# A change to a kernel

A Trainium2 kernel in raw Bass. Each change is traced through the code before it is run; then its result is given, and at the end why.

## The inputs

From the reference program:

~~~python
D_MODEL = 1024
BATCH = 1
SEQ = 256
DEPTH = 2
HEAD_DIM = 64
MOBA_HEADS = 8
SWA_HEADS = 8
SWA_KV_HEADS = 2
MOBA_WIDTH = MOBA_HEADS * HEAD_DIM
SWA_WIDTH = SWA_HEADS * HEAD_DIM
SWA_KV_WIDTH = SWA_KV_HEADS * HEAD_DIM
MIX_WIDTH = MOBA_WIDTH + SWA_WIDTH
IN_WIDTH = 3 * MOBA_WIDTH + SWA_WIDTH + 2 * SWA_KV_WIDTH
MOBA_BLOCK = 256
MOBA_TOPK = 3
MOBA_Q_CHUNK = 32
SWA_WINDOW = 128
D_FF = -(-8 * D_MODEL // (3 * 256)) * 256
ROPE_THETA = 10000.0
EPS = 1e-6
NEG_INF = -1e30
SPLIT_OFFSETS = [MOBA_WIDTH, 2 * MOBA_WIDTH, 3 * MOBA_WIDTH,
                 3 * MOBA_WIDTH + SWA_WIDTH, 3 * MOBA_WIDTH + SWA_WIDTH + SWA_KV_WIDTH]
kernel_name = "hymba_moba_swa_sink_sandwich_trunk"
_drawn_inputs = setup_inputs
def setup_inputs(seed: int = 0) -> dict:
    key = jax.random.key(seed)
    ks = jax.random.split(key, 16)
    f32 = jnp.float32
    def nrm(k, shape, scale):
        return jax.random.normal(k, shape, f32) * scale
    def gain(k, width):
        return 1.0 + 0.05 * jax.random.normal(k, (DEPTH, width), f32)
    return {
        "x": jax.random.normal(ks[0], (BATCH, SEQ, D_MODEL), f32),
        "w_in": nrm(ks[1], (DEPTH, D_MODEL, IN_WIDTH), D_MODEL ** -0.5),
        "b_in": nrm(ks[2], (DEPTH, IN_WIDTH), 0.02),
        "w_out": nrm(ks[3], (DEPTH, MIX_WIDTH, D_MODEL), MIX_WIDTH ** -0.5),
        "g_attn_pre": gain(ks[4], D_MODEL),
        "g_attn_post": gain(ks[5], D_MODEL),
        "g_moba_out": gain(ks[6], MOBA_WIDTH),
        "g_swa_out": gain(ks[7], SWA_WIDTH),
        "attn_sinks": nrm(ks[8], (DEPTH, SWA_HEADS), 0.5),
        "g_ffn_pre": gain(ks[9], D_MODEL),
        "g_ffn_post": gain(ks[10], D_MODEL),
        "w_gate": nrm(ks[11], (DEPTH, D_MODEL, D_FF), D_MODEL ** -0.5),
        "w_up": nrm(ks[12], (DEPTH, D_MODEL, D_FF), D_MODEL ** -0.5),
        "w_down": nrm(ks[13], (DEPTH, D_FF, D_MODEL), D_FF ** -0.5),
    }
def setup_inputs(seed=0):
    import zlib
    import numpy as np
    out = dict(_drawn_inputs(seed))
    spreads = {}
    factors = {'attn_sinks': 3.348}
    for name, (base, spread) in spreads.items():
        noise = np.random.default_rng([zlib.crc32(name.encode()), seed]).standard_normal(out[name].shape)
        drawn = base * np.exp(spread * noise) if base else spread * noise
        out[name] = __import__('jax').numpy.asarray(drawn.astype(out[name].dtype))
    for name, factor in factors.items():
        out[name] = (out[name] * factor).astype(out[name].dtype)
    return out
~~~

## The kernel

This version passes the check below. Parts that the changes do not touch are left out, as marked.

~~~python
from contextlib import ExitStack
import concourse.bass as bass
from concourse import mybir
F32 = mybir.dt.float32
F32R = mybir.dt.float32r
BF16 = mybir.dt.bfloat16
ACT = mybir.ActivationFunctionType
ALU = mybir.AluOpType
AX = mybir.AxisListType
P = 128
D = 1024
T = 2
SEQ = P * T
HEAD = 64
HEADS = 8
GROUP = HEADS * HEAD
KV = 2 * HEAD
IN = 4 * GROUP + 2 * KV
FF = 2816
BANK = 512
SCALE = HEAD ** -0.5
EPS = 1e-6
NEG = -1e30
MOBA, SWA = 0, 1
BLOCK = 2048
BLOCKS = [("in", 0, 8, 3 * GROUP + GROUP, 256)]
for col in (3 * GROUP, GROUP, 0, 2 * GROUP):
    BLOCKS += [("in", k, 4, col, BANK) for k in (0, 4)]
FIRST_OUT = len(BLOCKS)
BLOCKS += [("out", k, 4, col, BANK) for k in (4, 0) for col in (0, BANK)]
FIRST_FFN = len(BLOCKS)
FFN_CHUNKS = -(-FF // BANK)
# ... lines 33 to 35 left out
FIRST_DOWN = len(BLOCKS)
KF = FF // P
KF_OWN = 20
BLOCKS += [("down", k, 2, 0, D) for k in range(0, KF, 2)]
NB = len(BLOCKS)
PROJ_COLS = [(4 * GROUP, 256), (3 * GROUP, BANK), (GROUP, BANK), (0, BANK), (2 * GROUP, BANK)]
RAW = 3
SLOTS = 4
SKIP_AT = 38
def slot(b, slots=SLOTS):
    return b % slots if b < SKIP_AT else (b - NB) % slots
def before(b, slots=SLOTS):
    c = b - 1
    while slot(c % NB, slots) != slot(b, slots):
        c -= 1
    return c
def freed_by(b):
    needs = [max(before(x) for x in range(c + 1)) for c in range(NB)]
    return [c for c in range(NB) if needs[c] == b]
def completes(b, t):
    m, k0, nk, col, n = BLOCKS[b]
    if m == "down":
        return [("down", t, c) for c in range(2)] if k0 + nk == KF else []
    if m == "out":
        return [("out", t, col // BANK)] if k0 == 0 else []
    if k0 + nk < D // P:
        return []
    return [("proj", (b + 1) // 2, t)] if m == "in" else [(m, col // BANK, t)]
ROUNDS = [(0, (0, 1, 2, 3)), (1, (0, 1)), (1, (2, 3))]
class Order:
    def __init__(self, names):
        self.names = list(names)
        self.at = {n: i for i, n in enumerate(self.names)}
        self.n = len(self.names)
        self.said = 0
    def tick(self, name):
        assert self.names[self.said % self.n] == name, (self.names[self.said % self.n], name)
        self.said += 1
    def before(self, L, name):
        return L * self.n + self.at[name]
    def done(self, L, name):
        return L * self.n + self.at[name] + 1
HOLDS = [[] for _ in range(8)]
for ci in range(5):
    for t in range(T):
        HOLDS[2 - 2 * t + ci % 2].append(("proj", ci, t))
for c in range(2):
    HOLDS[2 + c].append(("out", 0, c))
    HOLDS[c].append(("out", 1, c))
for c in range(FFN_CHUNKS):
    for t in range(T):
        HOLDS[2 - 2 * t].append(("gate", c, t))
# ... lines 88 to 101 left out
BANK_OF = {name: b for b in range(8) for name in HOLDS[b]}
def trunk(nc, x_in, b_in, g_attn_pre, g_attn_post, g_moba, g_swa, sinks_in,
          g_ffn_pre, g_ffn_post, w_blocks, cos_in, sin_in, xT_first_in, xT_second_in, out):
    depth = b_in.shape[0]
    with ExitStack() as ctx:
        def sb(name, shape, dt=F32):
            return ctx.enter_context(nc.sbuf_tensor(name, shape, dt))
        def sem(name):
            return ctx.enter_context(nc.semaphore(name))
# ... lines 111 to 132 left out
        still = work[:, 9, :].bitcast(BF16)
# ... lines 134 to 156 left out
        bank = [ctx.enter_context(nc.psum_tensor(f"bank{b}", [P, BANK], F32)) for b in range(8)]
# ... lines 158 to 184 left out
        rstd_x_ready = sem("rstd_x_ready")
        squares_y = sem("squares_y")
        rstd_y_ready = sem("rstd_y_ready")
        rotated = sem("rotated")
        max_ready = sem("max_ready")
        sink_arg_ready = sem("sink_arg_ready")
        sink_exp_ready = sem("sink_exp_ready")
        probsT_used = sem("probsT_used")
        o_ready = sem("o_ready")
        rstd_o_ready = sem("rstd_o_ready")
        o_scaled = sem("o_scaled")
        eps_added = sem("eps_added")
        half_ready = sem("half_ready")
        squares_ready = [sem(f"squares_ready{t}") for t in range(T)]
        crossed_in = [sem(f"crossed_in{t}") for t in range(T)]
        f_hi_ready = sem("f_hi_ready")
        f_lo_ready = sem("f_lo_ready")
        pool_step = sem("pool_step")
        dve_step = sem("dve_step")
        HELD = [Order(names) for names in HOLDS]
        RAW_IN = [Order([b for b in range(NB) if slot(b, RAW) == n]) for n in range(RAW)]
        USED = Order([b for b in range(NB) if not completes(b, T - 1)])
        tiles = [(ph, t) for ph in range(2) for t in range(T)]
        X_READY, ROWS, SQ_X, R_X, R_Y = (Order(tiles) for _ in range(5))
        SQ_Y = Order([(ph, t, c) for ph, t in tiles for c in range(2)])
        groups = [(SWA, 0), (SWA, 1), (MOBA, 0), (MOBA, 1)]
        O_READY, R_O, O_SCALED = (Order(groups) for _ in range(3))
        later = [(1, 1), (2, 0), (2, 1), (3, 0), (3, 1)]
        turns = [[(0, 0), (0, 1), (1, 0)] + later, [(0, 0), (1, 0), (0, 1)] + later]
        def turned(L, key):
            return len(turns[0]) * L + turns[min(L, 1)].index(key) + 1
        rounds = [(g, r) for g in (SWA, MOBA) for r in range(3)]
        MAX = Order(rounds)
        PV = Order([(g, r, j) for g, r in rounds for j in range(2) if r == 1 or j == 0])
        SINK_ARG, SINK_EXP = Order([0, 1]), Order([0, 1])
        HIT = Order([("ht", 0, 0, 0), ("ht", 0, 0, 1), ("ht", 0, 1, 0), ("ht", 0, 1, 1), ("mix", SWA, 0),
                     ("mix", SWA, 1), ("mix", MOBA, 0), ("mix", MOBA, 1), ("ht", 1, 0, 0), ("ht", 1, 0, 1),
                     ("ht", 1, 1, 0), ("ht", 1, 1, 1)])
        F_PARTS = Order([(c, t) for c in range(FFN_CHUNKS) for t in range(T)])
        def transposed(name):
            if name[0] == "ht":
                return actT, 4 * name[3], 4, name[2]
            if name[0] == "mix":
                return actT, 4 * name[1], 4, name[2]
            if 4 * name[1] < KF_OWN:
                return fT, 4 * name[1], 4, name[2]
            return actT, 4 * name[1] - KF_OWN, KF - 4 * name[1], name[2]
        def f_blocks(c):
            return min(4, KF - 4 * c)
        def f_count(L, c):
            return L * FFN_CHUNKS + c + 1
        def f_view(c, t):
            return crossed[t][:, 0:f_blocks(c) * P].rearrange("p (i k b) -> p k i b", i=4, b=32)
        def f_part(s, c, t):
            dst, k, nk, _ = transposed(("ft", c, t))
            return dst[s][:, k:k + nk, tokens(t)].rearrange("p k (i b) -> p k i b", b=32)
        def tokens(t):
            return slice(t * P, (t + 1) * P)
        def broadcast(row, width):
            return row.rearrange("(a n) -> a n", a=1).broadcast_to([P, width])
        block = ctx.enter_context(nc.Block())
        @block.sync
        def _(sp):
            def place_free(sem, count):
                sp.wait_ge(sem, count)
                sp.sem_inc(places_free, 1)
            def load_block(L, b, wait=True):
                r = slot(b, RAW)
                if wait:
                    place_free(lo_ready, L * NB + before(b, RAW) + 1)
                sp.dma_start(raw[:, r, :], w_blocks[L, b]).then_inc(raw_in[r], 16)
            def load_bias(L, ci):
                col, n = PROJ_COLS[ci]
                sp.dma_start(bias[:, ci % 2, 0:n], broadcast(b_in[L, col:col + n], n)).then_inc(bias_in[ci % 2], 16)
            def load_sinks(L):
                sp.dma_start(sinks[:].rearrange("p j i -> p (j i)"), broadcast(sinks_in[L], HEADS)
                             ).then_inc(sinks_loaded, 16)
            def projected(L, ci, t):
                name = ("proj", ci, t)
                place_free(drained[BANK_OF[name]], HELD[BANK_OF[name]].done(L, name) + 1)
            def exchange(L, c, t):
                place_free(squares_ready[t], f_count(L, c))
                if L or c:
                    place_free(f_lo_ready, F_PARTS.before(L, (c, t)) - 1)
                n = 32 * f_blocks(c)
                for i in range(4):
                    for j in range(4):
                        sp.dma_start(work[32 * j:32 * j + 32, 4 + t, i * n:(i + 1) * n],
                                     work[32 * i:32 * i + 32, 2 + t, j * n:(j + 1) * n]).then_inc(crossed_in[t], 16)
            def load_first(half):
                part = slice(half * BLOCK // 2, (half + 1) * BLOCK // 2)
                sp.dma_start(raw[:, 0, part], w_blocks[0, 0, :, part]).then_inc(raw_in[0] if half else first_half_in, 16)
            load_first(0)
            load_first(1)
            load_block(0, 1, wait=False)
            load_block(0, 2, wait=False)
            load_bias(0, 0)
            sp.dma_start(cos[:], cos_in.rearrange("(t p) n -> p t n", p=P)).then_inc(tables_in, 16)
            sp.dma_start(sin[:], sin_in.rearrange("(t p) n -> p t n", p=P)).then_inc(tables_in, 16)
            sp.dma_start(x[:, 0, :], x_in[0, 0:P, :]).then_inc(x_in_done[0], 16)
            sp.dma_start(x[:, 1, :], x_in[0, P:SEQ, :]).then_inc(x_in_done[1], 16)
            load_block(0, 3)
            load_sinks(0)
            load_bias(0, 1)
            for L in range(depth):
                for b in range(RAW + 1, NB):
                    load_block(L, b)
                    if b == 6:
                        place_free(rows_ready, ROWS.done(L, (0, 1)))
                        sp.dma_start(gain_a[:, 0:GROUP], broadcast(g_moba[L], GROUP)).then_inc(gain_a_in, 16)
                        sp.dma_start(gain_a[:, GROUP:D], broadcast(g_swa[L], GROUP)).then_inc(gain_a_in, 16)
                        sp.dma_start(gain_b[:], broadcast(g_attn_post[L], D)).then_inc(gain_b_in, 16)
                    if b == 7:
                        projected(L, 0, 1)
                        load_bias(L, 2)
                    if b == 9:
                        projected(L, 1, 1)
                        load_bias(L, 3)
                    if b == 11:
                        projected(L, 2, 1)
                        load_bias(L, 4)
                    if b == 15:
                        projected(L, 4, 1)
                        sp.dma_start(gain_ffn, broadcast(g_ffn_pre[L], D)).then_inc(gain_ffn_in, 16)
                    for c in range(FFN_CHUNKS):
                        if b == FIRST_FFN + 4 * c + (8 if c == FFN_CHUNKS - 1 else 10):
                            for t in range(T):
                                exchange(L, c, t)
                    if b == 24:
                        place_free(x_ready, X_READY.done(L, (0, 1)))
                        sp.dma_start(gain_b[:], broadcast(g_ffn_post[L], D)).then_inc(gain_b_in, 16)
                if L < depth - 1:
                    following = L + 1
                    place_free(rows_ready, ROWS.done(L, (1, 1)))
                    sp.dma_start(gain_a[:], broadcast(g_attn_pre[following], D)).then_inc(gain_a_in, 16)
                    load_bias(following, 0)
                    load_bias(following, 1)
                    load_sinks(following)
                    for b in range(RAW + 1):
                        load_block(following, b)
            sp.wait_ge(x_ready, X_READY.done(depth - 1, (1, 0)))
            sp.dma_start(out[0, tokens(0), :], x[:, 0, :]).then_inc(out_done, 16)
            for c in range(2):
                sp.wait_ge(half_ready, c + 1)
                cols = slice(c * BANK, (c + 1) * BANK)
                sp.dma_start(out[0, tokens(1), cols], x[:, 1, cols]).then_inc(out_done, 16)
            sp.wait_ge(out_done, 16 * 3)
        @block.gpsimd
        def _(pool):
            for b in range(8):
                pool.sem_inc(drained[b], 1)
            pool.sem_inc(block_used, USED.n)
            for t in range(T):
                for half in range(2):
                    b = BANK_OF["ht", 0, t, half]
                    HELD[b].tick(("ht", 0, t, half))
                    pool.sem_inc(full[b], 1)
                    pool.sem_inc(drained[b], 1)
                    HIT.tick(("ht", 0, t, half))
                    pool.sem_inc(hiT_ready, 1)
                ROWS.tick((0, t))
                pool.sem_inc(rows_ready, 1)
            nc.gpsimd.memset(ident[:], 0.0).then_inc(const_ready, 1)
            nc.gpsimd.memset(masks[:], 0.0).then_inc(const_ready, 1)
            nc.gpsimd.memset(minus_half, -0.5).then_inc(const_ready, 1)
            nc.gpsimd.memset(eps, EPS).then_inc(const_ready, 1)
            pool.wait_ge(const_ready, 4)
            nc.gpsimd.affine_select(out=ident[:], in_=ident[:], compare_op=ALU.not_equal, fill=1.0, base=0,
                                    pattern=[[-1, P]], channel_multiplier=1).then_inc(const_ready, 1)
            for n in (1, 3):
                nc.gpsimd.affine_select(out=masks[:, n, :], in_=masks[:, n, :], compare_op=ALU.is_ge, fill=NEG,
                                        base=0, pattern=[[-1, P]], channel_multiplier=1).then_inc(const_ready, 1)
            nc.gpsimd.affine_select(out=masks[:, 2, :], in_=masks[:, 2, :], compare_op=ALU.is_gt, fill=NEG,
                                    base=0, pattern=[[1, P]], channel_multiplier=-1).then_inc(const_ready, 1)
            PER_LAYER = 12
            n_step = [0]
            def link(L, ins):
                n_step[0] += 1
                ins.then_inc(pool_step, 1)
                pool.wait_ge(pool_step, n_step[0])
            def rms_x(L, ph, t):
                pool.wait_ge(squares_x, SQ_X.done(L, (ph, t)))
                nc.gpsimd.tensor_tensor(ss_x[:, t:t + 1], ss_x[:, t:t + 1], eps, ALU.add).then_inc(eps_added, 1)
                pool.wait_ge(eps_added, R_X.done(L, (ph, t)))
                nc.gpsimd.tensor_tensor(rstd_x[:, t:t + 1], ss_x[:, t:t + 1], minus_half, ALU.pow
                                        ).then_inc(rstd_x_ready, 1)
                R_X.tick((ph, t))
            def rms_y(L, ph, t):
                pool.wait_ge(squares_y, SQ_Y.done(L, (ph, t, 0)))
                link(L, nc.gpsimd.tensor_tensor(ss_y[:, t, 0:1], ss_y[:, t, 0:1], eps, ALU.add))
                pool.wait_ge(squares_y, SQ_Y.done(L, (ph, t, 1)))
                link(L, nc.gpsimd.tensor_tensor(ss_y[:, t, 0:1], ss_y[:, t, 0:1], ss_y[:, t, 1:2], ALU.add))
                nc.gpsimd.tensor_tensor(rstd_y[:, t:t + 1], ss_y[:, t, 0:1], minus_half, ALU.pow
                                        ).then_inc(rstd_y_ready, 1)
                R_Y.tick((ph, t))
            def rms_o(L, g, t):
                b = BANK_OF["pv", g, t]
                pool.wait_ge(drained[b], HELD[b].done(L, ("pv", g, t)) + 1)
                link(L, nc.gpsimd.tensor_tensor(ss_o[:, t:t + 1], ss_o[:, t:t + 1], eps, ALU.add))
                nc.gpsimd.tensor_tensor(rstd_o[:, t:t + 1], ss_o[:, t:t + 1], minus_half, ALU.pow
                                        ).then_inc(rstd_o_ready, 1)
                R_O.tick((g, t))
            pool.wait_ge(const_ready, 8)
            rms_x(0, 0, 0)
            rms_x(0, 0, 1)
            for L in range(depth):
                rms_o(L, SWA, 0)
                rms_o(L, SWA, 1)
# ... lines 393 to 406 left out
        def _(act):
            def hi(L, b, wait=True):
                r = slot(b, RAW)
                act.wait_ge(raw_in[r], RAW_IN[r].done(L, b) * 16)
                last = before(b)
                if last < 0 and completes(last % NB, T - 1):
                    pass
                elif completes(last % NB, T - 1):
                    name = completes(last, T - 1)[-1]
                    act.wait_ge(full[BANK_OF[name]], HELD[BANK_OF[name]].done(L, name))
                elif wait:
                    act.wait_ge(block_used, USED.done(L, last % NB) + (USED.n if last >= 0 else 0))
                nc.scalar.activation(w["h"][:, slot(b), :], raw[:, r, :], ACT.Copy).then_inc(hi_ready, 1)
            def hi_early(half):
                act.wait_ge(raw_in[0] if half else first_half_in, 16)
                part = slice(half * BLOCK // 2, (half + 1) * BLOCK // 2)
                nc.scalar.activation(w["h"][:, 0, part], raw[:, 0, part], ACT.Copy
                                     ).then_inc(hi_ready if half else hi_half, 1)
            def hiT_early(t, half):
                if half == 0:
                    act.wait_ge(xT_in_done[t], 16)
                for k in range(4 * half, 4 * half + 4):
                    nc.scalar.activation(actT["h"][:, k, tokens(t)], xT[t][:, k, :], ACT.Copy, scale=gT[:, k:k + 1]
                                         ).then_inc(hiT_first[t], 1)
            def after(L, b):
                for c in freed_by(b):
                    hi(L, c)
            def hiT(L, name):
                b = BANK_OF[name]
                dst, k, nk, t = transposed(name)
                act.wait_ge(full[b], HELD[b].done(L, name))
                nc.scalar.activation(dst["h"][:, k:k + nk, tokens(t)],
                                     bank[b][:, 0:nk * P].rearrange("p (k n) -> p k n", k=nk), ACT.Copy
                                     ).then_inc(hiT_ready, 1)
                HIT.tick(name)
            def hi_f(L, c, t):
                act.wait_ge(crossed_in[t], 256 * f_count(L, c))
                nc.scalar.activation(f_part("h", c, t), f_view(c, t), ACT.Copy).then_inc(f_hi_ready, 1)
                F_PARTS.tick((c, t))
            def sum_x(L, ph, t):
                into = junk[ph][t] if (L, ph) != (0, 0) else work[:, t, :].bitcast(BF16)
                nc.scalar.activation(into, x[:, t, :], ACT.Square, scale=D ** -0.5,
                                     accum_out=ss_x[:, t:t + 1]).then_inc(squares_x, 1)
                SQ_X.tick((ph, t))
            def sum_y(L, ph, t, halves=(0, 1)):
                for c in halves:
                    name = ("down" if ph else "out", t, c)
                    b = BANK_OF[name]
                    act.wait_ge(full[b], HELD[b].done(L, name))
                    nc.scalar.activation(y[t][:, c, :], bank[b][:], ACT.Square, scale=D ** -0.5,
                                         accum_out=ss_y[:, t, c:c + 1]).then_inc(squares_y, 1)
                    SQ_Y.tick((ph, t, c))
            def keep_qk(L, ci, t):
                b = BANK_OF["qk", ci, t]
                act.wait_ge(full[b], HELD[b].done(L, ("qk", ci, t)))
                dst = (kT[SWA], qT[SWA], kT[MOBA], qT[MOBA])[ci]
                n = dst.shape[1]
                nc.scalar.activation(dst[:, :, tokens(t)], bank[b][:, 0:n * P].rearrange("p (i n) -> p i n", i=n),
                                     ACT.Copy).then_inc(drained[b], 1)
# ... lines 466 to 479 left out
            def keep_probsT(L, g, r):
                for j in range(2):
                    act.wait_ge(full[4 + j], HELD[4 + j].done(L, ("pt", g, r, j)))
                    if (g, r) != (SWA, 0):
                        pg, pr = rounds[rounds.index((g, r)) - 1]
                        if j == 0 or pr == 1:
                            act.wait_ge(probsT_used, PV.done(L, (pg, pr, j)))
                        else:
                            act.wait_ge(full[7], HELD[7].done(L, ("pv", pg, ROUNDS[pr][0])))
                    nc.scalar.activation(probsT[:, j, :], bank[4 + j][:], ACT.Copy).then_inc(drained[4 + j], 1)
            def sink_exps(L, t):
                act.wait_ge(sink_arg_ready, SINK_ARG.done(L, t))
                nc.scalar.activation(sink_exp[:], sink_exp[:], ACT.Exp).then_inc(sink_exp_ready, 1)
                SINK_EXP.tick(t)
            def sum_o(L, g, t):
                b = BANK_OF["pv", g, t]
                act.wait_ge(o_ready, O_READY.done(L, (g, t)))
                nc.scalar.activation(bank[b][:], o[t], ACT.Square, scale=GROUP ** -0.5, accum_out=ss_o[:, t:t + 1]
                                     ).then_inc(drained[b], 1)
            def silus(L, c, t):
                n = min(BANK, FF - c * BANK)
                b = BANK_OF["gate", c, t]
                act.wait_ge(full[b], HELD[b].done(L, ("gate", c, t)))
                if c == 0:
                    act.wait_ge(rstd_x_ready, R_X.done(L, (1, t)))
                else:
                    bu = BANK_OF["up", c - 1, t]
                    act.wait_ge(drained[bu], HELD[bu].done(L, ("up", c - 1, t)) + 1)
                nc.scalar.activation(silu[t][:, 0:n], bank[b][:, 0:n], ACT.Silu, scale=rstd_x[:, t:t + 1]
                                     ).then_inc(drained[b], 1)
# ... lines 510 to 520 left out
            sum_x(0, 0, 0)
            act.wait_ge(x_in_done[1], 16)
            sum_x(0, 0, 1)
            hi(0, 3)
            for L in range(depth):
                if L == 0:
                    after(L, 0)
                    keep_qk(L, 0, 0)
                    keep_qk(L, 1, 0)
                    after(L, 1)
                    after(L, 2)
                else:
                    hiT(L, ("ht", 0, 1, 0))
                    hiT(L, ("ht", 0, 1, 1))
                    keep_qk(L, 0, 0)
                    keep_qk(L, 1, 0)
                    after(L, 0)
                    after(L, 1)
                    after(L, 2)
                exps(L, SWA, 0)
                sink_exps(L, 0)
                keep_qk(L, 0, 1)
                keep_probsT(L, SWA, 0)
                after(L, 3)
                keep_qk(L, 1, 1)
                after(L, 4)
                exps(L, SWA, 1)
                sum_o(L, SWA, 0)
                keep_probsT(L, SWA, 1)
                keep_qk(L, 2, 0)
                exps(L, SWA, 2)
                sink_exps(L, 1)
                keep_qk(L, 2, 1)
                keep_probsT(L, SWA, 2)
                after(L, 5)
                after(L, 6)
                keep_qk(L, 3, 0)
                sum_o(L, SWA, 1)
                keep_qk(L, 3, 1)
                exps(L, MOBA, 0)
                hiT(L, ("mix", SWA, 0))
                keep_probsT(L, MOBA, 0)
                after(L, 7)
                exps(L, MOBA, 1)
                hiT(L, ("mix", SWA, 1))
                sum_o(L, MOBA, 0)
                keep_probsT(L, MOBA, 1)
                after(L, 8)
                hiT(L, ("mix", MOBA, 0))
                exps(L, MOBA, 2)
                keep_probsT(L, MOBA, 2)
                sum_o(L, MOBA, 1)
                sum_y(L, 0, 0)
                after(L, 9)
                hiT(L, ("mix", MOBA, 1))
                act.wait_ge(x_ready, X_READY.done(L, (0, 0)))
                sum_x(L, 1, 0)
                after(L, 10)
                hiT(L, ("ht", 1, 0, 0))
                hiT(L, ("ht", 1, 0, 1))
                sum_y(L, 0, 1, (0,))
                after(L, 11)
                sum_y(L, 0, 1, (1,))
                after(L, 12)
                act.wait_ge(x_ready, X_READY.done(L, (0, 1)))
                sum_x(L, 1, 1)
                hiT(L, ("ht", 1, 1, 0))
                hiT(L, ("ht", 1, 1, 1))
                silus(L, 0, 0)
                after(L, 13)
                after(L, 14)
                silus(L, 0, 1)
                after(L, 15)
                after(L, 16)
                for c in range(1, FFN_CHUNKS):
                    b = FIRST_FFN + 4 * c
                    after(L, b)
                    silus(L, c, 0)
                    silus(L, c, 1)
                    after(L, b + 1)
                    hi_f(L, c - 1, 0)
                    hi_f(L, c - 1, 1)
                    for q in range(2, 2 if c == FFN_CHUNKS - 1 else 4):
                        after(L, b + q)
                for b in range(FIRST_DOWN, NB - 4):
                    after(L, b)
                    if b == FIRST_DOWN + 2:
                        hi_f(L, FFN_CHUNKS - 1, 0)
                        hi_f(L, FFN_CHUNKS - 1, 1)
                sum_y(L, 1, 0)
                if L < depth - 1:
                    hi(L + 1, 0)
                    act.wait_ge(x_ready, X_READY.done(L, (1, 0)))
                    sum_x(L + 1, 0, 0)
                    hiT(L + 1, ("ht", 0, 0, 0))
                    hiT(L + 1, ("ht", 0, 0, 1))
                    hi(L + 1, 1)
                    hi(L + 1, 2)
                sum_y(L, 1, 1)
                if L < depth - 1:
                    hi(L + 1, 3)
                    act.wait_ge(x_ready, X_READY.done(L, (1, 1)))
                    sum_x(L + 1, 0, 1)
        @block.vector
        def _(dve):
            PER_LAYER = 20
            n_step = [0]
            def link(L, ins):
                n_step[0] += 1
                ins.then_inc(dve_step, 1)
                dve.wait_ge(dve_step, n_step[0])
            def lo(L, b):
                dve.wait_ge(hi_ready, L * NB + b + 1)
                nc.vector.tensor_tensor(w["l"][:, slot(b), :], raw[:, slot(b, RAW), :],
                                        w["h"][:, slot(b), :].bitcast(F32), ALU.subtract).then_inc(lo_ready, 1)
            def after(L, b):
                for c in freed_by(b):
                    lo(L, c)
            def lo_early(half):
                dve.wait_ge(hi_ready if half else hi_half, 1)
                part = slice(half * BLOCK // 2, (half + 1) * BLOCK // 2)
                nc.vector.tensor_tensor(w["l"][:, 0, part], raw[:, 0, part], w["h"][:, 0, part].bitcast(F32),
                                        ALU.subtract).then_inc(lo_ready if half else lo_half, 1)
            def loT_early(t, half):
                for k in range(4 * half, 4 * half + 4):
                    dve.wait_ge(hiT_first[t], k + 1)
                    nc.vector.scalar_tensor_tensor(actT["l"][:, k, tokens(t)], xT[t][:, k, :], gT[:, k:k + 1],
                                                   actT["h"][:, k, tokens(t)].bitcast(F32), ALU.mult, ALU.subtract
                                                   ).then_inc(loT_first[t], 1)
            def loT(L, name):
                b = BANK_OF[name]
                dst, k, nk, t = transposed(name)
                dve.wait_ge(hiT_ready, HIT.done(L, name))
                nc.vector.tensor_tensor(dst["l"][:, k:k + nk, tokens(t)],
                                        bank[b][:, 0:nk * P].rearrange("p (k n) -> p k n", k=nk),
                                        dst["h"][:, k:k + nk, tokens(t)].bitcast(F32), ALU.subtract
                                        ).then_inc(drained[b], 1)
            def scale_rows(L, ph, t):
                if ph == 0:
                    dve.wait_ge(gain_a_in, L * 3 * 16)
                else:
                    dve.wait_ge(gain_ffn_in, (L + 1) * 16)
                gain = gain_ffn if ph else gain_a[:]
                nc.vector.tensor_tensor(y[t].rearrange("p a n -> p (a n)"), x[:, t, :], gain, ALU.mult
                                        ).then_inc(rows_ready, 1)
                ROWS.tick((ph, t))
            def project(L, ci, t):
                b = BANK_OF["proj", ci, t]
                n = PROJ_COLS[ci][1]
                if t == 0:
                    dve.wait_ge(bias_in[ci % 2], (L * (3 - ci % 2) + ci // 2 + 1) * 16)
                if ci == 0:
                    dve.wait_ge(rstd_x_ready, R_X.done(L, (0, t)))
                dve.wait_ge(full[b], HELD[b].done(L, ("proj", ci, t)))
                dst = v[MOBA][:, t, :] if ci == 4 else stage
                if ci < 4 and (L, ci, t) != (0, 0, 0):
                    dve.wait_ge(rotated, turned(L, (ci, t)) - 1)
                if ci == 0:
                    n = KV
                    nc.vector.scalar_tensor_tensor(v[SWA][:, t, :], bank[b][:, KV:2 * KV], rstd_x[:, t:t + 1],
                                                   bias[:, 0, KV:2 * KV], ALU.mult, ALU.add)
                nc.vector.scalar_tensor_tensor(dst[:, 0:n], bank[b][:, 0:n], rstd_x[:, t:t + 1],
                                               bias[:, ci % 2, 0:n], ALU.mult, ALU.add).then_inc(drained[b], 1)
                if ci < 4:
                    rotate(L, ci, t, n)
            def rotate(L, ci, t, n):
                half = HEAD // 2
                heads = n // HEAD
                b = BANK_OF["proj", ci, t]
# ... lines 690 to 750 left out
            def scale_o(L, g, t):
                if (g, t) == (SWA, 0):
                    dve.wait_ge(gain_a_in, (L * 3 + 2) * 16)
                dve.wait_ge(rstd_o_ready, R_O.done(L, (g, t)))
                nc.vector.scalar_tensor_tensor(o[t], o[t], rstd_o[:, t:t + 1], gain_a[:, g * GROUP:(g + 1) * GROUP],
                                               ALU.mult, ALU.mult).then_inc(o_scaled, 1)
                O_SCALED.tick((g, t))
            def scale_y(L, ph, t):
                for c in range(2):
                    name = ("down" if ph else "out", t, c)
                    b = BANK_OF[name]
                    if (t, c) == (0, 0):
                        dve.wait_ge(gain_b_in, (L * 2 + ph + 1) * 16)
                    dve.wait_ge(squares_y, SQ_Y.done(L, (ph, t, c)))
                    nc.vector.tensor_tensor(y[t][:, c, :], bank[b][:], gain_b[:, c * BANK:(c + 1) * BANK], ALU.mult
                                            ).then_inc(drained[b], 1)
            def update_x(L, ph, t):
                b = BANK_OF["down" if ph else "out", t, 1]
                dve.wait_ge(drained[b], HELD[b].done(L, ("down" if ph else "out", t, 1)) + 1)
                dve.wait_ge(rstd_y_ready, R_Y.done(L, (ph, t)))
                nc.vector.scalar_tensor_tensor(x[:, t, :], y[t].rearrange("p a n -> p (a n)"), rstd_y[:, t:t + 1],
                                               x[:, t, :], ALU.mult, ALU.add).then_inc(x_ready, 1)
                X_READY.tick((ph, t))
            def finish_x():
                name = ("down", 1, 1)
                b = BANK_OF[name]
                dve.wait_ge(drained[b], HELD[b].done(depth - 1, name) + 1)
                dve.wait_ge(rstd_y_ready, R_Y.done(depth - 1, (1, 1)))
                for c in range(2):
                    cols = slice(c * BANK, (c + 1) * BANK)
                    nc.vector.scalar_tensor_tensor(x[:, 1, cols], y[1][:, c, :], rstd_y[:, 1:2], x[:, 1, cols],
                                                   ALU.mult, ALU.add).then_inc(half_ready, 1)
            def swiglu(L, c, t):
                n = min(BANK, FF - c * BANK)
                b = BANK_OF["up", c, t]
                dve.wait_ge(full[b], HELD[b].done(L, ("up", c, t)))
                bg = BANK_OF["gate", c, t]
                dve.wait_ge(drained[bg], HELD[bg].done(L, ("gate", c, t)) + 1)
                if c:
                    dve.wait_ge(squares_ready[t], f_count(L, c - 1))
                nc.vector.scalar_tensor_tensor(f[t][:, 0:n], bank[b][:, 0:n], rstd_x[:, t:t + 1], silu[t][:, 0:n],
                                               ALU.mult, ALU.mult).then_inc(drained[b], 1)
            def squares_f(L, c, t):
                b = BANK_OF["up", c, t]
                n = P * f_blocks(c)
                dve.wait_ge(drained[b], HELD[b].done(L, ("up", c, t)) + 1)
                if L or c:
                    dve.wait_ge(crossed_in[t], 256 * (f_count(L, c) - 1))
                nc.vector.transpose(squares[t][:, 0:n].rearrange("p (j k b) -> p j k b", j=4, b=32),
                                    f[t][:, 0:n].rearrange("p (k j b) -> p j k b", j=4, b=32)
                                    ).then_inc(squares_ready[t], 1)
            def lo_f(L, c, t):
                dve.wait_ge(f_hi_ready, F_PARTS.done(L, (c, t)))
                nc.vector.tensor_tensor(f_part("l", c, t), f_view(c, t), f_part("h", c, t).bitcast(F32), ALU.subtract
                                        ).then_inc(f_lo_ready, 1)
            nc.vector.memset(still, 0.0).then_inc(still_ready, 1)
            dve.wait_ge(xT_in_done[0], 16)
# ... lines 808 to 816 left out
            for L in range(depth):
# ... lines 818 to 824 left out
                    project(L, 1, 1)
                    after(L, 1)
                    after(L, 2)
                    normalise(L, SWA, 0)
                    maxima(L, SWA, 1)
                    project(L, 2, 0)
                else:
                    project(L, 0, 0)
                    lo(L, 3)
                    loT(L, ("ht", 0, 1, 0))
                    loT(L, ("ht", 0, 1, 1))
                    project(L, 1, 0)
                    project(L, 0, 1)
                    after(L, 0)
                    after(L, 1)
                    maxima(L, SWA, 0)
                    project(L, 1, 1)
                    project(L, 2, 0)
                    after(L, 2)
                    normalise(L, SWA, 0)
                    maxima(L, SWA, 1)
                project(L, 2, 1)
                if L:
                    after(L, 3)
                project(L, 3, 0)
                maxima(L, SWA, 2)
                if L == 0:
                    after(L, 3)
                scale_o(L, SWA, 0)
                after(L, 4)
                project(L, 3, 1)
                normalise(L, SWA, 1)
                after(L, 5)
                maxima(L, MOBA, 0)
                project(L, 4, 0)
                scale_o(L, SWA, 1)
                loT(L, ("mix", SWA, 0))
                after(L, 6)
                after(L, 7)
                normalise(L, MOBA, 0)
                maxima(L, MOBA, 1)
                project(L, 4, 1)
                loT(L, ("mix", SWA, 1))
                scale_o(L, MOBA, 0)
                after(L, 8)
                loT(L, ("mix", MOBA, 0))
                maxima(L, MOBA, 2)
                normalise(L, MOBA, 1)
                scale_y(L, 0, 0)
                scale_o(L, MOBA, 1)
                update_x(L, 0, 0)
                loT(L, ("mix", MOBA, 1))
                dve.wait_ge(x_ready, X_READY.done(L, (0, 0)))
                scale_rows(L, 1, 0)
                after(L, 9)
                loT(L, ("ht", 1, 0, 0))
                loT(L, ("ht", 1, 0, 1))
                after(L, 10)
                after(L, 11)
                scale_y(L, 0, 1)
                update_x(L, 0, 1)
                dve.wait_ge(x_ready, X_READY.done(L, (0, 1)))
                scale_rows(L, 1, 1)
                after(L, 12)
                loT(L, ("ht", 1, 1, 0))
                loT(L, ("ht", 1, 1, 1))
                after(L, 13)
                after(L, 14)
                swiglu(L, 0, 0)
                after(L, 15)
                squares_f(L, 0, 0)
                swiglu(L, 0, 1)
                after(L, 16)
                squares_f(L, 0, 1)
                for c in range(1, FFN_CHUNKS):
                    b = FIRST_FFN + 4 * c
                    end = b + (1 if c == FFN_CHUNKS - 1 else 3)
                    after(L, b)
                    for q in range(b + 1, end):
                        after(L, q)
                        if q == b + 1:
                            lo_f(L, c - 1, 0)
                            lo_f(L, c - 1, 1)
                    if c == FFN_CHUNKS - 1:
                        lo_f(L, c - 1, 0)
                        lo_f(L, c - 1, 1)
                    swiglu(L, c, 0)
                    swiglu(L, c, 1)
                    squares_f(L, c, 0)
                    after(L, end)
                    squares_f(L, c, 1)
                for b in range(FIRST_DOWN, NB - 4):
                    after(L, b)
                    if b == FIRST_DOWN + 2:
                        lo_f(L, FFN_CHUNKS - 1, 0)
                        lo_f(L, FFN_CHUNKS - 1, 1)
                scale_y(L, 1, 0)
                update_x(L, 1, 0)
                if L < depth - 1:
                    dve.wait_ge(x_ready, X_READY.done(L, (1, 0)))
                    scale_rows(L + 1, 0, 0)
                    lo(L + 1, 0)
                    loT(L + 1, ("ht", 0, 0, 0))
                    loT(L + 1, ("ht", 0, 0, 1))
                    lo(L + 1, 1)
                    lo(L + 1, 2)
                scale_y(L, 1, 1)
                if L == depth - 1:
                    finish_x()
                else:
                    update_x(L, 1, 1)
                    dve.wait_ge(x_ready, X_READY.done(L, (1, 1)))
                    scale_rows(L + 1, 0, 1)
                assert n_step[0] == (L + 1) * PER_LAYER, n_step
        @block.tensor
        def _(pe):
            def claim(L, name):
                b = BANK_OF[name]
                HELD[b].tick(name)
                pe.wait_ge(drained[b], HELD[b].before(L, name) + 1)
                return bank[b]
            def landed(L, name):
                b = BANK_OF[name]
                pe.wait_ge(drained[b], HELD[b].done(L, name) + 1)
            def multiply(L, t, b, halves=(0, 1)):
                m, k0, nk, col, n = BLOCKS[b]
                first = k0 == (4 if m == "out" else 0)
                final = completes(b, t)
                if m == "in":
                    names = [("proj", (b + 1) // 2, t)]
                elif m == "down":
                    names = [("down", t, c) for c in range(2)]
                elif m == "out":
                    names = [("out", t, col // BANK)]
                else:
                    names = [(m, col // BANK, t)]
                if halves[0] == 0:
                    if t == 0:
                        pe.wait_ge(lo_ready, L * NB + b + 1)
                    if first:
                        for name in names:
                            claim(L, name)
                left, at = (fT, k0) if m == "down" else (actT, k0)
                if m == "down" and k0 >= KF_OWN:
                    left, at = actT, k0 - KF_OWN
                n = min(n, BANK)
                right = {s: w[s][:, slot(b), :].rearrange("p (k n) -> p k n", k=nk) for s in "hl"}
                steps = [(k, s, r, name) for k in range(halves[0] * nk // 2, (halves[-1] + 1) * nk // 2)
                         for s, r in (("h", "h"), ("h", "l"), ("l", "h")) for name in names]
                if final:
                    steps.sort(key=lambda step: names.index(step[3]))
                for k, s, r, name in steps:
                    c = name[2] if m == "down" else 0
                    ins = nc.tensor.matmul(bank[BANK_OF[name]][:, 0:n], left[s][:, at + k, tokens(t)],
                                           right[r][:, k, c * BANK:c * BANK + n],
                                           start=first and k == 0 and (s, r) == ("h", "h"),
                                           stop=name in final and k == nk - 1 and (s, r) == ("l", "h"))
                    if name in final and k == nk - 1 and (s, r) == ("l", "h"):
                        ins.then_inc(full[BANK_OF[name]], 1)
                if t == T - 1 and halves[-1] == 1 and not final:
                    ins.then_inc(block_used, 1)
                    USED.tick(b)
            def early(b, t, half, *parts, last=False):
                name = ("proj", b, t)
                nk, n = BLOCKS[b][2], BLOCKS[b][4]
                ks = range(half * nk // 2, (half + 1) * nk // 2) if b == 0 else range(nk)
                right = {s: w[s][:, b, :].rearrange("p (k n) -> p k n", k=nk) for s in "hl"}
                for s, r in parts:
                    pe.wait_ge(lo_half if r == "l" and (b, half) == (0, 0) else
                               hi_half if (b, half) == (0, 0) else
                               lo_ready if r == "l" else hi_ready, 1 if (b, half) == (0, 0) else b + 1)
                    for k in ks:
                        first = k == 0 and (s, r) == ("h", "h")
                        if first:
                            claim(0, name)
                        pe.wait_ge((loT_first if s == "l" else hiT_first)[t], k + 1)
# ... lines 1001 to 1004 left out
            def warm(n):
                pe.wait_ge(still_ready, 1)
                for _ in range(n):
                    nc.tensor.matmul(bank[5][:], still[:, 0:P], still[:, P:P + BANK], start=True, stop=True)
            def transpose(L, name, src, n):
                out_ = claim(L, name)
                for q in range(n):
                    ins = nc.tensor.transpose(out_[:, q * P:(q + 1) * P], src(q), ident[:])
                ins.then_inc(full[BANK_OF[name]], 1)
            def rows(L, ph, t):
                pe.wait_ge(rows_ready, ROWS.done(L, (ph, t)))
                for half in range(2):
                    transpose(L, ("ht", ph, t, half), lambda q: y[t][:, half, q * P:(q + 1) * P], 4)
            def qk(L, ci, t):
                pe.wait_ge(rotated, turned(L, (ci, t)))
                transpose(L, ("qk", ci, t), lambda q: roped[ci, t][:, q * P:(q + 1) * P], 1 if ci == 0 else 4)
# ... lines 1021 to 1036 left out
            def probs_transposed(L, g, r, j):
                pe.wait_ge(drained[4 + j], HELD[4 + j].done(L, ("scores", g, r, j)) + 1)
                transpose(L, ("pt", g, r, j), lambda q: probs[:, j, q * P:(q + 1) * P], 4)
            def values(L, g, r, j):
# ... lines 1041 to 1049 left out
                for n, i in enumerate(pairs):
                    h = 4 * j + i
                    cols = slice(h * HEAD, (h + 1) * HEAD) if g == MOBA else slice(j * HEAD, (j + 1) * HEAD)
                    for kb in range(blocks):
                        at = (n * blocks + kb) * P
                        ins = nc.tensor.matmul(bank[b][:, h * HEAD:(h + 1) * HEAD], probsT[:, j, at:at + P],
                                               v[g][:, kb, cols], start=kb == 0, stop=kb == blocks - 1)
                if j == 1 and r != 1:
# ... lines 1058 to 1061 left out
            def mix(L, g, t):
                pe.wait_ge(o_scaled, O_SCALED.done(L, (g, t)))
                transpose(L, ("mix", g, t), lambda q: o[t][:, q * P:(q + 1) * P], 4)
            def f_landed(L, c):
                pe.wait_ge(f_lo_ready, F_PARTS.done(L, (c, T - 1)))
            def rows_landed(L, ph, t):
                for half in range(2):
                    landed(L, ("ht", ph, t, half))
# ... lines 1070 to 1085 left out
            for L in range(depth):
# ... lines 1087 to 1200 left out
                rows_landed(L, 1, 0)
                b = FIRST_FFN
                multiply(L, 0, b)
                multiply(L, 0, b + 1)
# ... lines 1205 to 1211 left out
                multiply(L, 1, b + 3)
                for c in range(1, FFN_CHUNKS):
                    b = FIRST_FFN + 4 * c
                    for q in range(2 if c == FFN_CHUNKS - 1 else 4):
                        multiply(L, 0, b + q)
                        multiply(L, 1, b + q)
                f_landed(L, FFN_CHUNKS - 3)
                for b in range(FIRST_DOWN, NB - 4):
                    multiply(L, 0, b)
                    multiply(L, 1, b)
                f_landed(L, FFN_CHUNKS - 1)
                for b in range(NB - 4, NB):
                    multiply(L, 0, b)
# ... lines 1225 to 1229 left out
def kernel(**inputs):
# ... lines 1231 to 1252 left out
    args = [nc.dram_tensor("in_" + n, a.shape, mybir.dt.from_np(a.dtype), kind="ExternalInput").ap()
            for n, a in arrays.items()]
    args.append(nc.dram_tensor("out", (1, SEQ, D), F32, kind="ExternalOutput").ap())
# ... lines 1256 to 1259 left out
~~~

## The check

Each version is built for the chip and then run in the instruction-level simulator with its race detector on. The run must end, and the outputs must be finite and agree with the reference within bounds. A version can fail by a data race, a semaphore race, a deadlock, NaN or inf, wrong values, a read of memory that it has not written, or a refusal by the build. The simulator fills memory that was never written with NaN and refuses most reads of bytes that still belong to an earlier tile.

## Change 1, to the kernel above

~~~diff
--- before.py
+++ after.py
@@ -262,12 +262,13 @@
             def projected(L, ci, t):
                 name = ("proj", ci, t)
                 place_free(drained[BANK_OF[name]], HELD[BANK_OF[name]].done(L, name) + 1)
-            def exchange(L, c, t):
-                place_free(squares_ready[t], f_count(L, c))
-                if L or c:
-                    place_free(f_lo_ready, F_PARTS.before(L, (c, t)) - 1)
+            def exchange(L, c, t, half):
+                if half == 0:
+                    place_free(squares_ready[t], f_count(L, c))
+                    if L or c:
+                        place_free(f_lo_ready, F_PARTS.before(L, (c, t)) - 1)
                 n = 32 * f_blocks(c)
-                for i in range(4):
+                for i in (2 * half, 2 * half + 1):
                     for j in range(4):
                         sp.dma_start(work[32 * j:32 * j + 32, 4 + t, i * n:(i + 1) * n],
                                      work[32 * i:32 * i + 32, 2 + t, j * n:(j + 1) * n]).then_inc(crossed_in[t], 16)
@@ -307,9 +308,9 @@
                         projected(L, 4, 1)
                         sp.dma_start(gain_ffn, broadcast(g_ffn_pre[L], D)).then_inc(gain_ffn_in, 16)
                     for c in range(FFN_CHUNKS):
-                        if b == FIRST_FFN + 4 * c + (8 if c == FFN_CHUNKS - 1 else 10):
-                            for t in range(T):
-                                exchange(L, c, t)
+                        after_swiglu = b - (FIRST_FFN + 4 * c + 9)
+                        if 0 <= after_swiglu < 4:
+                            exchange(L, c, after_swiglu // 2, after_swiglu % 2)
                     if b == 24:
                         place_free(x_ready, X_READY.done(L, (0, 1)))
                         sp.dma_start(gain_b[:], broadcast(g_ffn_post[L], D)).then_inc(gain_b_in, 16)
@@ -598,15 +599,17 @@
                     silus(L, c, 0)
                     silus(L, c, 1)
                     after(L, b + 1)
-                    hi_f(L, c - 1, 0)
-                    hi_f(L, c - 1, 1)
-                    for q in range(2, 2 if c == FFN_CHUNKS - 1 else 4):
-                        after(L, b + q)
+                    if c < FFN_CHUNKS - 1:
+                        after(L, b + 2)
+                        hi_f(L, c - 1, 0)
+                        hi_f(L, c - 1, 1)
+                        after(L, b + 3)
                 for b in range(FIRST_DOWN, NB - 4):
                     after(L, b)
-                    if b == FIRST_DOWN + 2:
-                        hi_f(L, FFN_CHUNKS - 1, 0)
-                        hi_f(L, FFN_CHUNKS - 1, 1)
+                    for c, at in ((FFN_CHUNKS - 2, 1), (FFN_CHUNKS - 1, 5)):
+                        if b == FIRST_DOWN + at:
+                            hi_f(L, c, 0)
+                            hi_f(L, c, 1)
                 sum_y(L, 1, 0)
                 if L < depth - 1:
                     hi(L + 1, 0)
@@ -902,22 +905,25 @@
                     after(L, b)
                     for q in range(b + 1, end):
                         after(L, q)
-                        if q == b + 1:
-                            lo_f(L, c - 1, 0)
-                            lo_f(L, c - 1, 1)
-                    if c == FFN_CHUNKS - 1:
+                    if c < FFN_CHUNKS - 1:
                         lo_f(L, c - 1, 0)
                         lo_f(L, c - 1, 1)
                     swiglu(L, c, 0)
                     swiglu(L, c, 1)
-                    squares_f(L, c, 0)
+                    if c < FFN_CHUNKS - 1:
+                        squares_f(L, c, 0)
                     after(L, end)
-                    squares_f(L, c, 1)
+                    if c < FFN_CHUNKS - 1:
+                        squares_f(L, c, 1)
                 for b in range(FIRST_DOWN, NB - 4):
                     after(L, b)
-                    if b == FIRST_DOWN + 2:
-                        lo_f(L, FFN_CHUNKS - 1, 0)
-                        lo_f(L, FFN_CHUNKS - 1, 1)
+                    for c, at in ((FFN_CHUNKS - 2, 1), (FFN_CHUNKS - 1, 5)):
+                        if b == FIRST_DOWN + at:
+                            lo_f(L, c, 0)
+                            lo_f(L, c, 1)
+                    if b == FIRST_DOWN + 1:
+                        squares_f(L, FFN_CHUNKS - 1, 0)
+                        squares_f(L, FFN_CHUNKS - 1, 1)
                 scale_y(L, 1, 0)
                 update_x(L, 1, 0)
                 if L < depth - 1:
~~~

### Trace

1. Hunks, in diff order.
- SP `exchange` gains `half`. Only half 0 carries the `squares_ready[t]` and `f_lo_ready` waits. Each half issues 8 of the 16 DMAs from `work` row 2+t to row 4+t, on `crossed_in[t]`.
- The SP loop now issues one half of one tile after each of four consecutive block loads, starting at 22+4c.
- ACT: inside chunk c<5, `hi_f(c-1)` moves behind `after(L, b + 2)`. Parts of chunk 4 move to b = FIRST_DOWN+1, parts of chunk 5 to FIRST_DOWN+5.
- DVE: `lo_f` moves the same way. `squares_f` of the last chunk moves to FIRST_DOWN+1, behind `lo_f` of chunk 4.
- No buffer, bank, operand or shape is new.

2. Constants. FIRST_OUT = 9, FIRST_FFN = 13, FFN_CHUNKS = 6. The loops give four blocks to chunks 0..4 and two to chunk 5, so chunk c starts at 13+4c, FIRST_DOWN = 35 and NB = 46 (11 down blocks). With `SKIP_AT` 38, weight slots of 38..45 are 0,1,2,3,0,1,2,3. `before` gives 38→36, 39→37, 40→34, 41→35, 42→38, 43→39, 44→40, 45→41. With the running maximum, `freed_by` gives x→x+4 up to 33→37, nothing for 34 and 35, 36→38, 37→39,40,41, 38→42, 39→43, 40→44, 41→45. In the raw ring of three, predecessors are 38→37, 39→35, 40→36, 41→38, 42→39, 43→40, 44→41, 45→42.

3. Are all halves issued, once and in order? `after_swiglu = b - (22 + 4c)` is in 0..3 for c=0 at 22..25, c=1 at 26..29, c=2 at 30..33, c=3 at 34..37, c=4 at 38..41, c=5 at 42..45. The loop runs b from 4 to 45, so each value is visited. The order is (c,0,0), (c,0,1), (c,1,0), (c,1,1). Half 0 covers i = 0,1 and half 1 covers i = 2,3, with j in 0..3, so 16 DMAs × 16 = 256 still match `256 * f_count(L, c)`.

4. Does half 1 lose protection by having no wait? It sits later on the same SP stream than half 0, and that sequencer has already executed half 0's waits. Both halves read `squares[t]` and write `crossed[t]`, the buffers those waits cover. `F_PARTS.before(L, (c, t)) - 1` equals the count after (c-1,t), hence the last reader of `crossed[t]`: `lo_f` follows `hi_f` through `f_hi_ready`. The overwrite of `squares[t]` waits for `crossed_in[t]` at `256 * (f_count(L, c) - 1)`, the full count. The Trainium skill's DMA page says intermediate values of a DMA semaphore identify no landed bytes. Here every wait is on the complete total, and the next exchange cannot begin incrementing until that total has been consumed by `hi_f` and followed by `lo_f`. No early completions can fill the count.

5. Can SP stall in a middle chunk? Take c=2, b=21. ACT: hi 25, silus, hi 26, hi 27, then `hi_f(1)`, then hi 28. DVE: lo 25, 26, 27, `lo_f(1)`, swiglu, `squares_f(2,0)`, lo 28, `squares_f(2,1)`. `hi_f(1,1)` needs SP past load 29. Load 29 waits for lo 26; both hi 26 and lo 26 precede the chunk-1 parts on their engines. hi 27 needs block 23's use by PE. Its claim of up 2 needs `swiglu(1)`, and its lo 23 came from chunk 1. Then SP at b=30 waits for `squares_f(2,0)`, which needs raw blocks only through 27; `squares_f(2,1)` adds 28, already loaded. Closed in general: SP waits at 22+4c while DVE needs at most 20+4c.

6. First trip, c=0. SP reaches b=22 and waits for `squares_f(0,0)`. Before that DVE does lo 17, 18, `swiglu(0,0)`, lo 19. `squares_f(0,1)` follows lo 20. Blocks 17..20 are loaded before 22. PE's gate and up blocks 13..16 use lo values from `after` 9..12. `hi_f(0)` in chunk 1 needs SP past load 25, which waits for lo 22 = `after(L, 18)`, earlier on DVE than `lo_f(0)`. The extra `gain_b` load at b=24 waits for `x_ready` of phase (0,1), which DVE passed before the FFN. No cycle.

7. Chunk 4 to the down blocks. Chunk 4 (b=29) consumes parts of chunk 3: SP finishes them at 37, where load 37 waits for lo 34 = `after(L, 30)`, before `lo_f(3)`. In chunk 5 ACT does hi 37 and silus; DVE does lo 37, both swiglus and nothing for `after(L, 34)`. Load 38 waits for lo 37: met. At 38 the exchange of chunk 4 needs `squares_f(4,0)` and `lo_f(3,0)`, both from chunk 4.

8. Does parts-of-chunk-4 at FIRST_DOWN+1 = 36 deadlock? ACT first does hi 38, which waits for PE's use of block 36. PE passes `f_landed(L, FFN_CHUNKS - 3)`, i.e. chunk 3, whose `lo_f` is already done. lo 35 and 36 came from `after` 31 and 32. The down bank claims need earlier holders drained; the printed holders there, silus and `swiglu(5)`, precede this point (part of HOLDS is left out). So hi 38 runs, then DVE lo 38. Load 41, the last one before exchange (4,1,1), waits for exactly lo 38, which DVE executes before `lo_f(4,0)`. `hi_f(4)`, `lo_f(4)` proceed.

9. Then `squares_f(5)` at 36. It needs `drained` from `swiglu(5)` and `crossed_in` at 5 × 256 in layer 0; both are met after `lo_f(4)`. Could `f[t]` be overwritten in between? Its printed writer is `swiglu`, and the next call is in the next layer, or for an aliased row a later stage behind the final down product. The drained count may belong to a bank already claimed by down, but down is drained only by `scale_y`, later on DVE, so no other increment can meet the wait.

10. Chunk 5 exchange. Load 42 waits for lo 39, made by `after(L, 37)`, behind `squares_f(5)`. hi 39 needs PE's 37, hi 40 needs up 5 complete, hi 41 needs PE's 35: all available, with raw 39..41 loaded. Exchange (5,0) at 42 has `squares_f(5,0)` and `lo_f(4,0)`. Load 43 needs lo 40, 44 needs lo 41, 45 needs lo 42 = `after(L, 38)`. Parts of chunk 5 are consumed at b=40, after hi 44 and lo 44, so lo 42 is long done and SP can finish exchange (5,1,1). PE waits in `f_landed(5)` only after block 41, so ACT's hi 44 (PE block 40) and hi 45 (block 41) still progress.

11. Does PE read parts too early? Blocks 35..41 are k = 0..13, within chunks 0..3 (k ≤ 15). Blocks 42..45 hold k = 14..21 and follow `f_landed(5)`. Chunk 4 writes k 16..19 of `fT` while PE reads at most k 13: disjoint. Chunk 5 writes `actT` columns 0,1; its chain runs from `swiglu(5)` on `full` of up 5, after PE's last gate/up read of `actT`.

12. Bookkeeping. `F_PARTS.tick` order on ACT is chunks 0..3 in chunks 1..4, then 4, then 5: matches. DVE's `n_step` is untouched, since `squares_f` and `lo_f` do not use `link`. `places_free` increments keep their number per layer; it is declared in left-out lines, and no printed line waits on it. Layer 1's first exchange waits for `f_lo_ready` 11, (5,0) of layer 0: consistent.

13. Weighing. Every moved wait has its producer earlier on its engine. The riskiest access is exchange (4,1), spread over loads 40 and 41, against `hi_f(4)`; it closes because load 41 waits for lo 38 and `after(L, b)` precedes the parts on both engines. The forecast is a pass, with remaining doubt in the left-out HOLDS and aliasing lines.

Verdict before the run: it passes the check (chance of passing: 88 in 100).

### Result

The version passed the check. It also gave the right result on a Trainium2 chip.

## Why change 1 passed

A near version deadlocked:

~~~text
DeadlockException: Deadlock detected!
simulate(): machine quiescent with 54 timeline(s) still parked — deadlock:
  core 0 I-1356: parked on SemWait { wait: SyncWait { sync_type: semaphore, id: 164, ant_name: Some("crossed_in1"), wait_mode: sem_ge_imm, wait_value: Some(1280), wait_reg: None }, receive_overhead_ns: 8 }
  core 0 I-2172: parked on SemWait { wait: SyncWait { sync_type: semaphore, id: 164, ant_name: Some("crossed_in1"), wait_mode: sem_ge_imm, wait_value: Some(1280), wait_reg: None }, receive_overhead_ns: 7 }
[cut]
~~~

From that version to this one:

~~~diff
--- before.py
+++ after.py
@@ -911,7 +911,9 @@
                     swiglu(L, c, 0)
                     swiglu(L, c, 1)
-                    squares_f(L, c, 0)
+                    if c < FFN_CHUNKS - 1:
+                        squares_f(L, c, 0)
                     after(L, end)
-                    squares_f(L, c, 1)
+                    if c < FFN_CHUNKS - 1:
+                        squares_f(L, c, 1)
                 for b in range(FIRST_DOWN, NB - 4):
                     after(L, b)
@@ -920,4 +922,7 @@
                             lo_f(L, c, 0)
                             lo_f(L, c, 1)
+                    if b == FIRST_DOWN + 1:
+                        squares_f(L, FFN_CHUNKS - 1, 0)
+                        squares_f(L, FFN_CHUNKS - 1, 1)
                 scale_y(L, 1, 0)
                 update_x(L, 1, 0)
~~~

The easiest place to break is the last FFN chunk. In layer 0, `squares_f(L, 5, 1)` must wait for `crossed_in[1]` at 256 × 5 = 1280, and SP now issues the two halves of exchange (4,1) only after block loads 40 and 41. Load 41 reuses the raw slot of block 38, so `load_block` first waits for `lo` 38. DVE runs that in `after(L, b)` at b = 36.

In this version `if b == FIRST_DOWN + 1:` places both last `squares_f` calls behind that `after(L, b)` on DVE. `lo` 38 releases load 41, the second half is issued, and the total reaches 1280.

The near version called `squares_f(L, c, 0)` and `squares_f(L, c, 1)` inside chunk 5, with `after(L, end)` freeing nothing for `end` = 34. DVE then waited for 1280 before `lo` 38. SP waited for `lo` 38 before the second half, so by the code `crossed_in1` could reach only 1024 + 128 = 1152. The message shows two waits on `crossed_in1` at 1280. I-2172 is likely DVE's `squares_f`, and I-1356 likely ACT's `hi_f(L, 4, 1)`.

The deciding rule is in the code: a wait must not precede, on its own engine, an instruction that its producer needs.

The trace in hindsight. The forecast was right. Step 8 decided it, by tying load 41 to `lo` 38, and step 9 placed `squares_f(5)` behind it on DVE; with that order reversed, this is the cycle that the near version closed. Steps 1 to 12 hold against the printed code. Step 13's "Every moved wait has its producer earlier on its engine" does not hold as worded: most of the moved waits (`crossed_in`, `squares_ready`, `f_lo_ready` and `f_hi_ready`) are met by another engine's work, and what counts is that no such wait stands before an instruction that its producer needs. Steps 8 and 9 rested partly on left-out lines: the rest of HOLDS and where `f` lies. The pass settles those doubts for this run in the simulator, and the chip gave the right result as reported.

To carry over. When a DMA exchange is split and spread behind ring-buffer loads, trace which load precedes its last piece and which engine frees that load's slot. Then check that no wait for the exchange's full count stands before that freeing instruction on the same engine.
